# A change to a kernel

A Trainium2 kernel in Tile. Each change is traced through the code before it is run; then its result is given, and at the end why.

## The inputs

From the reference program:

~~~python
D_MODEL = 1024
BATCH = 1
SEQ = 256
DEPTH = 2
HEAD_DIM = 64
ROPE_THETA = 10000.0
RET_HEADS = 4
RET_DK = 64
RET_DV = 64
RET_CHUNK = 128
SWA_Q_HEADS = 6
SWA_KV_HEADS = 2
SWA_WINDOW = 128
SWA_BLOCK = 128
MLA_HEADS = 6
MLA_Q_RANK = 384
MLA_KV_RANK = 256
MLA_NOPE = 64
MLA_ROPE = 32
MLA_V = 64
MLA_BLOCK = 128
RET_W = RET_HEADS * RET_DV
SWA_W = SWA_Q_HEADS * HEAD_DIM
MLA_W = MLA_HEADS * MLA_V
D_MIX = RET_W + SWA_W + MLA_W
IN_SIZES = (
    RET_HEADS * RET_DK,
    RET_HEADS * RET_DK,
    RET_W,
    RET_W,
    SWA_Q_HEADS * HEAD_DIM,
    SWA_KV_HEADS * HEAD_DIM,
    SWA_KV_HEADS * HEAD_DIM,
    MLA_Q_RANK,
    MLA_KV_RANK,
    MLA_ROPE,
)
IN_COLS = sum(IN_SIZES)
N_EXPERTS = 16
N_GROUPS = 4
EXPERTS_PER_GROUP = N_EXPERTS // N_GROUPS
TOP_K = 2
D_EXPERT = 256
DEEPNORM_ALPHA = (2 * DEPTH) ** 0.25
DEEPNORM_BETA = (8 * DEPTH) ** -0.25
LN_EPS = 1e-5
RMS_EPS = 1e-6
NEG_INF = -1e30
DEPTH_2 = 1
N_ATTN_HEADS = 8
ATTN_WIDTH = N_ATTN_HEADS * HEAD_DIM
def setup_inputs(seed=0):
    out = dict(first_inputs(seed))
    for name, value in second_inputs(seed + 1).items():
        if name != "x":
            out[name + "_2"] = value
    return out
def setup_inputs(seed=0):
    import zlib
    import numpy as np
    out = dict(_drawn_inputs(seed))
    spreads = {}
    factors = {'ret_gn_w': 8.0,
     'swa_sinks': 8.0,
     'mla_q_norm_w': 5.343,
     'mla_kv_norm_w': 5.265,
     'norm1_g_2': 4.31,
     'conv_b_2': 6.33,
     'b_rg_2': 38.221,
     'b_ig_2': 32.626,
     'q_norm_g_2': 8.0,
     'k_norm_g_2': 8.0,
     'norm2_g_2': 9.439}
    for name, (base, spread) in spreads.items():
        noise = np.random.default_rng([zlib.crc32(name.encode()), seed]).standard_normal(out[name].shape)
        drawn = base * np.exp(spread * noise) if base else spread * noise
        out[name] = __import__('jax').numpy.asarray(drawn.astype(out[name].dtype))
    for name, factor in factors.items():
        out[name] = (out[name] * factor).astype(out[name].dtype)
    return out
~~~

## The kernel

This version passes the check below. Parts that the changes do not touch are left out, as marked.

~~~python
import math
from contextlib import ExitStack, nullcontext
import numpy as np
import concourse.bass as bass
import concourse.tile as tile
from concourse import mybir
from concourse._compat import with_exitstack
F32 = mybir.dt.float32
F32R = mybir.dt.float32r
BF = mybir.dt.bfloat16
I32 = mybir.dt.int32
AF = mybir.ActivationFunctionType
OP = mybir.AluOpType
AX = mybir.AxisListType
PSUM = bass.MemoryType.PSUM
P = 128
S = 256
D = 1024
KD = 8
DEPTH = 2
ALPHA = (2 * DEPTH) ** 0.25
LN_EPS = 1e-5
RMS_EPS = 1e-6
NEG = -1e30
CAP = 32
NE = 16
LIMIT = CAP
NU, NV, NH = 25, 17, 10
POOL_LO = {("wo", 2): (0, 2, 4, 6)}
HP = 100
DEEP = 2
ZB = "AB"
LOADS = 0
GELU = 1
MOE_U, MOE_V = 25, 7
ORD = 0
BY_TILE = True
ORDER2 = (4, 5, 6, 7, 0, 1, 2, 3)
AHEAD_MIX, AHEAD_MOE, AHEAD_IF, AHEAD_MLP = 12, 24, 10, 7
CST = {}
def _constants():
    cols = []
    def put(name, a):
        a = np.asarray(a, np.float64).reshape(P, -1)
        CST[name] = (sum(c.shape[1] for c in cols), a.shape[1])
        cols.append(a)
    r = np.arange(P)
    put("ident", np.eye(P))
    pos = np.arange(S, dtype=np.float64)
    def ang(d):
        inv = 10000.0 ** (-np.arange(0, d, 2, dtype=np.float64) / d)
        return pos[:, None] * inv[None, :]
    a32 = ang(32)
    c32 = np.concatenate([np.cos(a32), np.cos(a32)], 1)
    s32 = np.concatenate([-np.sin(a32), np.sin(a32)], 1)
    ii, jj = r[:, None], r[None, :]
    put("cos32", c32.reshape(2, P, 32).transpose(1, 0, 2))
    put("sin32", s32.reshape(2, P, 32).transpose(1, 0, 2))
    put("cosT", np.tile(c32.T, (4, 1)))
    put("sinT", np.tile(s32.T, (4, 1)))
    a64 = ang(64).reshape(2, P, 32).transpose(1, 0, 2)
    put("cos64", np.cos(a64))
    put("sin64", np.sin(a64))
    lg = np.log(1.0 - 2.0 ** (-5.0 - np.arange(4, dtype=np.float64)))
    rel = np.arange(S)[None, :] - r[:, None]
    dec = np.stack([np.where(rel >= 0, np.exp(np.maximum(rel, 0) * g), 0.0) * 0.125 for g in lg], 1)
    put("decay", dec)
    put("ntri", np.where(ii >= jj, -1.0, 0.0))
    put("slot", np.tile(np.where(np.arange(CAP) < LIMIT, np.arange(CAP) - 10000.0, 1.0), (P, 1)))
    return np.concatenate(cols, 1).astype(np.float32)
MASKS = ("m_causal", "m_prev", "m_stick", "before")
def _masks():
    r = np.arange(P)
    ii, jj = r[:, None], r[None, :]
    return np.concatenate([np.where(jj > ii, NEG, 0.0), np.where(jj <= ii, NEG, 0.0), np.where(ii >= jj, NEG, 0.0),
                           np.where(ii < jj, 1.0, 0.0)], 1).astype(np.float32)
_constants()
N_CST = sum(n for _, n in CST.values())
@with_exitstack
def tile_hybrid(ctx: ExitStack, tc: tile.TileContext, A, out, taps=None):
    nc = tc.nc
    PE, ACT, DVE, POOL = nc.tensor, nc.scalar, nc.vector, nc.gpsimd
    def pool(name, bufs, **kw):
        return ctx.enter_context(tc.tile_pool(name=name, bufs=bufs, **kw))
    cpool = pool("cpool", 1)
    sp = pool("sp", 1)
    psA = pool("psA", 4, space=PSUM)
    psB = pool("psB", 4, space=PSUM)
    count = [0]
    SIZES = {"u": (1024, NU), "v": (1024, NV), "h": (512, NH)}
    def st(shape, dt, tag, bufs=1):
        count[0] += 1
        name = f"{tag}_{count[0]}"
        if tag not in SIZES:
            return sp.tile(shape, dt, tag=tag, name=name, bufs=bufs)
        n, bufs = SIZES[tag]
        t = sp.tile([P, n], dt, tag=tag, name=name, bufs=bufs)
        dims = shape[1:]
        v = t[:, :math.prod(dims)]
        if len(dims) > 1:
            names = "abcd"[:len(dims)]
            v = v.rearrange(f"p ({' '.join(names)}) -> p {' '.join(names)}", **dict(zip(names, dims)))
        return v
    def bank(which):
        count[0] += 1
        p = psA if which == "A" else psB
        return p.tile([P, 512], F32, tag="ps" + which, name=f"ps{which}_{count[0]}")
    def dma(out_, in_):
        ins = nc.sync.dma_start(out=out_, in_=in_)
        if ORD:
            tc.keep_in_program_order(ins)
        return ins
    def late(ins):
        tc.keep_in_program_order(ins)
    def tap(name, aps):
        if taps and name in taps:
            for n, a in enumerate(aps):
                dma(taps[name][:, n, :], a)
    plan, spare, between, rows2 = [], set(), {}, {}
    def rows(ap, k0, n):
        return ap[k0 * P:(k0 + n) * P, :].rearrange("(j p) c -> p j c", p=P)
    def planned(name, ap, ks):
        k0 = 0
        for u, n in enumerate(ks):
            plan.append(((name, u), rows(ap, k0, n), n, ap.shape[-1]))
            k0 += n
    def plan_quad(l, q, part):
        es = range(4 * q, 4 * q + 4)
        for u in range(4 if part == "g" else 2):
            for e in es:
                if part == "g":
                    ap = rows(A["exp_w_gate_up"][l, e], 2 * u, 2)
                else:
                    ap = rows(A["exp_w_down"][l, e], 0, 2)[:, :, u * 512:u * 512 + 512]
                plan.append(((part, l, e, u), ap, 2, 512))
# ... lines 136 to 165 left out
    def pump(n=None):
        if n is not None:
            ahead[0] = n
        while len(loaded) < min(len(plan), taken[0] + ahead[0]):
            if len(loaded) in between:
                l = between.pop(len(loaded))
                rows2[l] = [bcast_row(A[n][l], D, "v") for n in ("ln2_g", "ln2_b")]
                if l == DEPTH - 1:
                    rows2[l].append(bcast_row(A["norm1_g_2"][0], D, "v"))
                else:
                    load_prm(l + 1)
            _, ap, a, b = plan[len(loaded)]
            t = st([P, a, b], F32, "v" if len(loaded) in spare else "u")
            dma(t, ap)
            loaded.append(t)
    def take(name):
        assert plan[taken[0]][0] == name, (plan[taken[0]][0], name)
        t = loaded[taken[0]] if taken[0] < len(loaded) else None
        taken[0] += 1
        pump()
        if t is None:
            t = loaded[taken[0] - 1]
        loaded[taken[0] - 1] = None
        return t
    ready = {}
    def unit_hi(name):
        raw = take(name)
        _, a, b = raw.shape
        hi, lo = st([P, a, b], F32R, "u"), st([P, a, b], F32R, "u")
        ready[name] = raw, hi, lo
        return ACT.copy(hi, raw)
    def unit_lo(name, eng):
        raw, hi, lo = ready[name]
        eng.tensor_tensor(lo, raw, hi.bitcast(F32), op=OP.subtract)
    def unit(name):
        if name not in ready:
            unit_hi(name)
            unit_lo(name, POOL if name[0] in POOL_LO and name[1] in POOL_LO[name[0]] else DVE)
        _, hi, lo = ready.pop(name)
        return [(hi[:, j, :], lo[:, j, :]) for j in range(hi.shape[1])]
    def units(name, n, prep=None):
        for u in range(n):
            if prep:
                prep(u)
            for w in unit((name, u)):
                yield w
    cst = cpool.tile([P, N_CST], F32, tag="cst", name="cst")
    def cv(name):
        o, n = CST[name]
        return cst[:, o:o + n]
    def load_cst(first, last):
        a, b = CST[first][0], sum(CST[last])
        return dma(cst[:, a:b], A["cst"][:, a:b])
    load_cst("ident", "sin32")
    xT0 = [st([P, 2, S], F32, "h") for _ in range(4)]
    for n in range(4):
# ... lines 222 to 224 left out
    def load_prm(l):
        prms.append(st([P, 384 + 256 + 256 + 12], F32, "v"))
        dma(prms[0][:, :902], A["prm"][l].partition_broadcast(P))
# ... lines 228 to 232 left out
    pump(12)
    ident = cv("ident")
    identB = cpool.tile([P, P], BF, tag="identB", name="identB")
    POOL.tensor_copy(identB, ident)
    masks = {}
    for n, m in enumerate(MASKS):
        masks[m] = cpool.tile([P, P], BF, tag=m, name=m)
        POOL.tensor_copy(masks[m], msk[:, n])
    onesB = cpool.tile([P, P], BF, tag="onesB", name="onesB")
    POOL.memset(onesB, 1.0)
    nones = cpool.tile([P, P], F32, tag="nones", name="nones")
    POOL.memset(nones, -1.0)
    mhalf = cpool.tile([P, 8], F32, tag="mhalf", name="mhalf")
    POOL.memset(mhalf, -0.5)
    krt = cpool.tile([P, 2, P], F32, tag="krt", name="krt")
    POOL.memset(krt, 0.0)
    gpad = cpool.tile([P, 2, 16], F32, tag="gpad", name="gpad")
    vpad = cpool.tile([P, 2, 24], F32, tag="vpad", name="vpad")
# ... lines 251 to 253 left out
    def bcast_row(src, n, tag):
        t = st([P, n], F32, tag)
        dma(t, src.partition_broadcast(P))
        return t
    rw = cpool.tile([P, KD, NE], F32, tag="rw", name="rw")
    rbias = cpool.tile([P, NE], F32, tag="rbias", name="rbias")
    rwg = cpool.tile([P, KD, 2 * DEPTH, NE], F32, tag="rwg", name="rwg")
    lnT = cpool.tile([P, 2, DEPTH, KD], F32, tag="lnT", name="lnT")
    rwb = cpool.tile([P, DEPTH, NE], F32, tag="rwb", name="rwb")
    def late_constants():
        late(load_cst("cos64", "slot"))
        late(dma(rw, A["router_w"].rearrange("(j p) c -> p j c", p=P)))
        late(dma(rbias, A["router_bias"].partition_broadcast(P)))
        late(dma(lnT, A["ln1_t"]))
        POOL.tensor_scalar(rbias, rbias, 0.5, None, op0=OP.add)
        for l in range(DEPTH):
            for n in range(2):
                POOL.tensor_tensor(rwg[:, :, 2 * n + l], rw, lnT[:, n, l, :, None].to_broadcast([P, KD, NE]), op=OP.mult)
    def router_constants():
        ps = bank("B")
        for k in range(KD):
            PE.matmul(ps[:, :4 * NE], nones, rwg[:, k].rearrange("p n e -> p (n e)"), start=k == 0, stop=k == KD - 1)
        pv = ps[:, :4 * NE].rearrange("p (n e) -> p n e", n=4)
        ACT.activation(rwb, pv[:, 2:4], AF.Copy, scale=-1.0)
        DVE.scalar_tensor_tensor(rwg[:, :, 0:2], pv[:, None, 0:2].to_broadcast([P, KD, 2, NE]), 1.0 / D, rwg[:, :, 0:2],
                                 op0=OP.mult, op1=OP.add)
    def rpow(dst, src):
        n = src.shape[-1]
        POOL.tensor_tensor(dst, src, mhalf[:, :n], op=OP.pow)
    def split_out(dst_hi, dst_lo, src):
        ACT.copy(dst_hi, src)
        DVE.tensor_tensor(dst_lo, src, dst_hi.bitcast(F32), op=OP.subtract)
    def transposed(src, i, emit):
        for hf in range(2):
            ps = bank("B")
            for b in range(4):
                k = hf * 4 + b
                PE.transpose(ps[:, b * P:(b + 1) * P], src[:, k * P:(k + 1) * P], ident)
            emit(hf, i, ps.rearrange("p (b t) -> p b t", b=4))
    def new_T():
        t = [(st([P, 4, S], F32R, "v"), st([P, 4, S], F32R, "v")) for _ in range(2)]
        return t, [(t[k // 4][0][:, k % 4, :], t[k // 4][1][:, k % 4, :]) for k in range(KD)]
    def make_xT(src, i, t):
        def emit(hf, i, ps):
            d = (slice(None), slice(None), slice(i * P, (i + 1) * P))
            split_out(t[hf][0][d], t[hf][1][d], ps)
        transposed(src, i, emit)
    def mm3(ps, a, b, first, last, **kw):
        (ah, al), (bh, bl) = a, b
        PE.matmul(ps, ah, bh, start=first, stop=False, **kw)
        PE.matmul(ps, ah, bl, start=False, stop=False, **kw)
        PE.matmul(ps, al, bh, start=False, stop=last, **kw)
    def tk(x, i):
        return x[0][:, i * P:(i + 1) * P], x[1][:, i * P:(i + 1) * P]
    def cl(w, a, b):
        return w[0][:, a:b], w[1][:, a:b]
    def tok_proj(xT, name, nu, n, prep=None, by_tile=False):
        res = [bank("A") for _ in range(2)]
        ws = units(name, nu, prep)
        if by_tile:
            ws = list(ws)
            for i in range(2):
                for k, w in enumerate(ws):
                    mm3(res[i][:, :n], tk(xT[k], i), w, k == 0, k == KD - 1)
        else:
            for k, w in enumerate(ws):
                for i in range(2):
                    mm3(res[i][:, :n], tk(xT[k], i), w, k == 0, k == KD - 1)
        return res
    def chan_proj(xT, name, nu, nf, emit):
        res = [bank("A") for _ in range(nf // 2)]
        kw = dict(skip_group_check=True)
        for k, w in enumerate(units(name, nu)):
            for f in range(nf):
                mm3(res[f // 2][:, (f % 2) * S:(f % 2 + 1) * S], cl(w, f * P, f * P + P), xT[k],
                    k == 0 and f % 2 == 0, k == KD - 1 and f % 2 == 1, **kw)
        for f2, ps in enumerate(res):
            emit(f2, ps.rearrange("p (f t) -> p f t", f=2))
    def out_proj(mixT, name, order, held, region=None, hook=None):
        acc = [[bank("A") for _ in range(2)] for _ in range(2)]
        ws = []
        def go(i, n, w, hfs=(0, 1)):
            for hf in hfs:
                mm3(acc[i][hf], tk(mixT[order[n]], i), cl(w, hf * 512, hf * 512 + 512), n == 0, n == KD - 1)
        for n, w in enumerate(units(name, KD)):
            if n < KD - held:
                go(0, n, w)
                go(1, n, w)
            else:
                ws.append((n, w))
        if hook:
# ... lines 345 to 353 left out
    HALF = [slice(0, 512), slice(512, 1024)]
    def residual(dst, resid, scale, acc, hf):
        c = HALF[hf]
        if scale == 1.0:
            DVE.tensor_tensor(dst[:, c], acc[hf], resid[:, c], op=OP.add)
        else:
            DVE.scalar_tensor_tensor(dst[:, c], resid[:, c], scale, acc[hf], op0=OP.mult, op1=OP.add)
    def ln_scale(bs):
        mv = st([P, 2], F32, "bn_m", 2)
        rs = st([P, 2], F32, "bn_r", 2)
        DVE.bn_aggr(mv, bs)
        POOL.tensor_scalar(rs[:, 0:1], mv[:, 1:2], LN_EPS, None, op0=OP.add)
        rpow(rs[:, 1:2], rs[:, 0:1])
        return mv[:, 0:1], rs[:, 1:2]
    def ln_stats(r):
        bs = st([P, 2, 6], F32, "bn_s", 2)
        for hf in range(2):
            DVE.bn_stats(bs[:, hf, :], r[:, HALF[hf]])
        return ln_scale(bs)
    def rms_scale(r):
        jk = st([P, 1024], F32, "v")
        ss = st([P, 3], F32, "rms_s", 2)
        ACT.activation(jk, r, AF.Square, accum_out=ss[:, 0:1])
        POOL.tensor_scalar(ss[:, 1:2], ss[:, 0:1], 1.0 / D, RMS_EPS, op0=OP.mult, op1=OP.add)
        rpow(ss[:, 2:3], ss[:, 1:2])
        return ss[:, 2:3]
    def rms_apply(r, scale, g):
        o = st([P, D], F32, "v")
        for c in HALF:
            DVE.scalar_tensor_tensor(o[:, c], r[:, c], scale, g[:, c], op0=OP.mult, op1=OP.mult)
        return o
    BLK = (slice(0, 128), slice(128, 384))
    def softmax_p(s, scale, sink):
# ... lines 387 to 390 left out
        for i in range(2):
            DVE.reduce_max(mx[:, i:i + 1], s[:, BLK[i]], axis=AX.X)
        if sink is None:
            DVE.tensor_scalar(nm, mx, -scale, None, op0=OP.mult)
        else:
            DVE.tensor_scalar(nm, mx, -scale, sink[1], op0=OP.mult, op1=OP.min)
        for i in range(2):
            ACT.activation(p[:, BLK[i]], s[:, BLK[i]], AF.Exp, bias=nm[:, i:i + 1], scale=scale,
                           accum_out=sm[:, i:i + 1])
        if sink is not None:
            es = st([P, 2], F32, "sm_e", 4)
            ACT.activation(es, nm, AF.Exp, bias=sink[0])
# ... lines 403 to 407 left out
    def transposed_p(p):
        ps = bank("B")
        pT = st([P, 384], F32, "h")
        for b in range(3):
            PE.transpose(ps[:, b * P:(b + 1) * P], p[:, b * P:(b + 1) * P], ident)
        ACT.copy(pT, ps[:, :384])
        return pT
    def weighted_v(pTs, vs, dst):
        ps = bank("B")
        for blk in range(2):
            for n in range(2):
                r = slice(64 * n, 64 * n + 64)
                if blk == 0:
                    PE.matmul(ps[r, 0:S], vs[n](0), pTs[n][:, 0:S], start=True, stop=False)
                else:
                    PE.matmul(ps[r, P:S], vs[n](1), pTs[n][:, S:384], start=False, stop=True)
        split_out(dst[0], dst[1], ps[:, :S])
    def run_heads(heads):
        ps, pTs = [], []
        for n in range(len(heads) + 1):
            if n < len(heads):
                ps.append(heads[n][0]())
            if n:
                pTs.append(transposed_p(ps[n - 1]))
                if n % 2 == 0:
                    weighted_v(pTs[-2:], [heads[n - 2][1], heads[n - 1][1]], heads[n - 1][2])
    def mix_layer(l, xT, prep=None):
# ... lines 435 to 441 left out
        mv = svm[:, 256:].rearrange("p (i c) -> p i c", i=2)
        with (tc.manual_schedule(engines={ACT.engine, DVE.engine}) if prep else nullcontext()):
            c0 = tok_proj(xT, ("c0", l), 4, 512, prep, BY_TILE and l > 0)
        cn = [st([P, 640], F32, "v") for _ in range(2)]
        ss = [st([P, 6], F32, "ml_s", 2) for _ in range(2)]
        for i in range(2):
# ... lines 448 to 450 left out
            rpow(ss[i][:, 4:5], ss[i][:, 2:3])
            ACT.copy(sv[:, i, :], c0[i][:, 384:512])
            DVE.scalar_tensor_tensor(cn[i][:, :384], c0[i][:, :384], ss[i][:, 4:5], cqg, op0=OP.mult, op1=OP.mult)
        c1 = tok_proj(xT, ("c1", l), 3, 320)
# ... lines 455 to 470 left out
        for dst, d0, k0, n in ((cq, 0, 0, 2), (cq, 2, 2, 1), (ck, 0, 3, 2)):
            ps = bank("B")
            for k in range(n):
                for i in range(2):
                    PE.transpose(ps[:, k * S + i * P:k * S + (i + 1) * P], cn[i][:, (k0 + k) * P:(k0 + k + 1) * P], ident)
            split_out(dst[0][:, d0:d0 + n, :], dst[1][:, d0:d0 + n, :], ps[:, :n * S].rearrange("p (k t) -> p k t", k=n))
        cqT = [(cq[0][:, k, :], cq[1][:, k, :]) for k in range(3)]
# ... lines 478 to 482 left out
        def sq_emit(f2, ps):
            if f2 == 0:
                ACT.copy(sqT[:, 0:2, :], ps)
            else:
                DVE.tensor_copy(skz[0:64, 0, :], ps[0:64, 1, :])
                DVE.tensor_copy(skz[64:128, 1, :], ps[64:128, 1, :])
                ACT.copy(sqT[:, 2, :], ps[:, 0, :])
        chan_proj(xT, ("c4", l), 4, 4, sq_emit)
        mqk = [[st([P, 3, S], F32, "v") for _ in range(2)] for _ in range(2)]
# ... lines 492 to 495 left out
        def nope(dst, cT, ws):
            ps = [bank("A") for _ in range(2)]
            for k, w in enumerate(ws):
                for f in range(3):
                    mm3(ps[f // 2][:, (f % 2) * S:(f % 2 + 1) * S], cl(w, f * P, f * P + P), cT[k],
                        k == 0 and f % 2 == 0, k == len(cT) - 1 and f > 0, **kw)
            for f0, n, p in ((0, 2, ps[0]), (2, 1, ps[1])):
                pv = p[:, :n * S].rearrange("p (f t) -> p f t", f=n)
                ACT.copy(dst[0][0:64, f0:f0 + n, :], pv[0:64])
                DVE.tensor_copy(dst[1][64:128, f0:f0 + n, :], pv[64:128])
        nope(mqk[0], cqT, units(("uqn", l), 2))
# ... lines 507 to 512 left out
        for b in range(2):
            t = st([P, 2, S], F32, "h")
            tb = cv("cosT" if b == 0 else "sinT")
            DVE.tensor_tensor(t[:96], ps2[b][:96].rearrange("p (f t) -> p f t", f=2),
                              tb[:96, None, :].to_broadcast([96, 2, S]), op=OP.mult)
            rp.append(t)
        for h in range(6):
            r = 32 * (h % 3)
            d = 64 if h % 2 == 0 else 32
            DVE.tensor_tensor(mqk[0][h % 2][d:d + 32, h // 2, :], rp[0][r:r + 32, h // 3, :], rp[1][r:r + 32, h // 3, :],
                              op=OP.add)
        wk = list(units(("ukv", l), 2))
        nope(mqk[1], ckT, [cl(w, 0, 384) for w in wk])
        ps = bank("B")
        for i in range(2):
            PE.transpose(ps[:, i * P:(i + 1) * P], krt[:, i, :], ident)
        ACT.copy(mqk[1][0][64:96], ps[64:96, None, :S].to_broadcast([32, 3, S]))
        DVE.tensor_copy(mqk[1][1][32:64], ps[32:64, None, :S].to_broadcast([32, 3, S]))
        for i in range(2):
            ps = bank("A")
            for k in range(2):
                mm3(ps[:, :384], tk(ckT[k], i), cl(wk[k], 384, 768), k == 0, k == 1)
            ACT.copy(mv[:, i, :], ps[:, :384])
        heads = []
        for f in range(3):
            for g in range(2):
                h = 3 * g + f
                def scores(f=f, g=g, h=h):
                    s = bank("B")
                    PE.matmul(s[:, 0:P], sqT[:, f, 0:P], skz[:, g, 0:P], start=True, stop=False)
                    PE.matmul(s[:, 0:P], identB, masks["m_causal"], start=False, stop=True)
                    PE.matmul(s[:, P:384], sqT[:, f, P:S], skz[:, g, :], start=True, stop=False)
                    PE.matmul(s[:, P:S], identB, masks["m_prev"], start=False, stop=False)
                    PE.matmul(s[:, S:384], identB, masks["m_causal"], start=False, stop=True)
                    return softmax_p(s, 0.125, (snk[:, h:h + 1], nsnk[:, h:h + 1]))
                heads.append((scores, lambda j, g=g: sv[:, j, g * 64:(g + 1) * 64], mix[f]))
        for h in range(6):
            def scores(h=h):
                q, k = mqk[0][h % 2][:, h // 2, :], mqk[1][h % 2][:, h // 2, :]
                s = bank("B")
                PE.matmul(s[:, 0:P], q[:, 0:P], k[:, 0:P], start=True, stop=False)
                PE.matmul(s[:, 0:P], identB, masks["m_causal"], start=False, stop=True)
                PE.matmul(s[:, P:384], q[:, P:S], k, start=True, stop=False)
                PE.matmul(s[:, S:384], identB, masks["m_causal"], start=False, stop=True)
                return softmax_p(s, 96.0 ** -0.5, None)
# ... lines 558 to 568 left out
        for i in range(2):
# ... lines 570 to 582 left out
            for b in range(4):
                PE.transpose(ps[:, b * P:(b + 1) * P], rf[:, b * P:(b + 1) * P], ident)
            pb = ps.rearrange("p (b t) -> p b t", b=4)
            ts_ = slice(i * P, (i + 1) * P)
            ACT.copy(rqT[:, :, ts_], pb[:, 0:2, :])
            DVE.tensor_copy(kz[0:64, 0:4:2, ts_], pb[0:64, 2:4, :])
            ACT.copy(kz[64:128, 1:4:2, ts_], pb[64:128, 2:4, :])
        c3 = tok_proj(xT, ("c3", l), 4, 512)
        rvg = st([P, 2, 2, 256], F32, "v")
        rv, rg = rvg[:, 0], rvg[:, 1]
        for i in range(2):
            th = st([P, 256], F32, "h")
            ACT.copy(rv[:, i, :], c3[i][:, 0:256])
            ACT.activation(th, c3[i][:, 256:512], AF.Tanh, scale=0.5)
            DVE.scalar_tensor_tensor(th, th, 1.0, c3[i][:, 256:512], op0=OP.add, op1=OP.mult)
# ... lines 598 to 622 left out
        DVE.reduce_sum(mu, ro8, axis=AX.X)
# ... lines 624 to 626 left out
        DVE.reduce_sum(va, o2, axis=AX.X)
# ... lines 628 to 631 left out
        DVE.tensor_tensor(ov, ov, rg, op=OP.mult)
        for f in range(2):
            ps = bank("B")
            for i in range(2):
                PE.transpose(ps[:, i * P:(i + 1) * P], ov[:, i, f * P:(f + 1) * P], ident)
            split_out(mix[6 + f][0], mix[6 + f][1], ps[:, :S])
        tap(f"ret{l}", [m[0].bitcast(F32) for m in mix[6:8]])
        return mix
    def router(l, mix, X, gb):
        zT = [st([P, 4, S], F32, "v") for _ in range(2)]
        Z = [st([P, D], F32, "v") for _ in range(2)]
# ... lines 643 to 646 left out
        def tl(tag, n=NE, dt=F32):
            return [st([P, n], dt, "ro_" + tag, 2) for _ in T2]
        lt, th, bi, sc, m8, rep, m8b = tl("lt"), tl("th"), tl("bi"), tl("sc"), tl("m8", 8), tl("rep", 8), tl("m8b", 8)
        eq, vr, sel, selB, ga, pos, gsum = (tl("eq", 4), tl("vr"), tl("sel"), tl("selB", dt=BF), tl("gat"), tl("pos"),
                                            tl("gsum", 2))
        two = [st([P, 4, 6], F32, "ro_two", 2) for _ in T2]
        ban = {}
        def added(i, hf, acc):
            residual(Z[i], X[i], ALPHA, acc[i], hf)
            DVE.bn_stats(bs[i][:, hf, :], Z[i][:, HALF[hf]])
        def turned(i, hf):
            ps = bank("B")
            for b in range(4):
                k = hf * 4 + b
                PE.transpose(ps[:, b * P:(b + 1) * P], Z[i][:, k * P:(k + 1) * P], ident)
            ACT.copy(zT[hf][:, :, i * P:(i + 1) * P], ps.rearrange("p (b t) -> p b t", b=4))
        def logits(i):
            if i == 0:
                ban["lg"] = bank("B")
            lgi = ban["lg"][:, i * NE:(i + 1) * NE]
            for k in range(KD):
                PE.matmul(lgi, zT[k // 4][:, k % 4, i * P:(i + 1) * P], rwg[:, k, l, :], start=k == 0, stop=k == KD - 1)
        def normed(i):
            mean, rstd = stats[i]
            zh, zl = [st([P, D], F32R, "v") for _ in T2]
            zhl.append((zh, zl))
            for c in HALF:
                DVE.tensor_scalar(Z[i][:, c], Z[i][:, c], mean, rstd, op0=OP.subtract, op1=OP.mult)
                ACT.copy(zh[:, c], Z[i][:, c])
            for c in HALF:
                POOL.tensor_tensor(zl[:, c], Z[i][:, c], zh[:, c].bitcast(F32), op=OP.subtract)
        def chosen(i):
# ... lines 679 to 681 left out
            DVE.scalar_tensor_tensor(bi[i], th[i], 0.5, rbias, op0=OP.mult, op1=OP.add)
            b4, t = bi[i].rearrange("p (g a) -> p g a", g=4), two[i]
            DVE.tensor_tensor(t[:, :, 0:2], b4[:, :, 0:2], b4[:, :, 2:4], op=OP.add)
            DVE.tensor_tensor(t[:, :, 2:5], b4[:, :, 0:3], b4[:, :, 1:4], op=OP.add)
# ... lines 686 to 698 left out
        def ranked(i):
            if i == 0:
                ban["rk"] = bank("A")
            rk = ban["rk"][:, 32 * i:32 * i + 32]
            PE.matmul(rk[:, 0:16], masks["before"], selB[i], start=True, stop=True)
            PE.matmul(rk[:, 16:32], onesB, selB[i], start=True, stop=True)
            DVE.scalar_tensor_tensor(pos[i], sel[i], -10000.0, rk[:, 0:16], op0=OP.mult, op1=OP.add)
            sl = st([P, NE, CAP], F32R, "h")
            big = [P, NE, CAP]
            DVE.tensor_tensor(sl, pos[i][:, :, None].to_broadcast(big), cv("slot")[:, None, :].to_broadcast(big),
                              op=OP.is_equal)
            sel1.append(sl)
        def gates(i):
            DVE.tensor_scalar(sc[i], th[i], 0.5, 0.5, op0=OP.mult, op1=OP.add)
            DVE.tensor_tensor(ga[i], sel[i], sc[i], op=OP.mult)
            DVE.reduce_sum(gsum[i][:, 0:1], ga[i], axis=AX.X)
            DVE.reciprocal(gsum[i][:, 1:2], gsum[i][:, 0:1])
            DVE.tensor_scalar(ga[i], ga[i], gsum[i][:, 1:2], None, op0=OP.mult)
            DVE.reduce_max(cnt[:, i:i + 1], ban["rk"][:, 32 * i + 16:32 * i + 32], axis=AX.X)
        XG, X1 = [], []
        SW = NE // 2 * CAP
        def new_inputs():
            XG[:] = [st([P, 2, 2, SW], F32, "v") for _ in range(KD // 2)]
        def gather(half, i, k, ps):
            c = slice(k * P, (k + 1) * P)
            oh = sel1[i][:, 8 * half:8 * half + 8, :]
            for n in T2:
                PE.matmul(ps, zhl[i][n][:, c], oh, start=n == 0, stop=n == 1)
        def scaled(dst, k, ps, eng):
            g, b = lnT[:, 0, l, k:k + 1], lnT[:, 1, l, k:k + 1]
            if eng is DVE:
                DVE.tensor_scalar(dst, ps, g, b, op0=OP.mult, op1=OP.add)
            else:
                ACT.activation(dst, ps, AF.Identity, scale=g, bias=b)
        def second_half():
            new_inputs()
            for k in range(KD):
                ps = bank("AB"[k % 2])
                for i in T2:
                    gather(1, i, k, ps[:, i * SW:(i + 1) * SW])
                scaled(XG[k // 2][:, k % 2], k, ps.rearrange("p (t s) -> p t s", t=2), (ACT, DVE)[k % 2])
            for i in T2:
                X1.append(st([P, D], F32, "v"))
                POOL.tensor_tensor(X1[i], zhl[i][0].bitcast(F32), zhl[i][1].bitcast(F32), op=OP.add)
                for n, op in enumerate((OP.mult, OP.add)):
                    POOL.tensor_tensor(X1[i], X1[i], gb[n], op=op)
        def hook(i, hf, acc):
            added(i, hf, acc)
            if (i, hf) == (0, 1):
                stats.append(ln_scale(bs[0]))
            elif (i, hf) == (1, 0):
                turned(0, 0)
                turned(0, 1)
                normed(0)
        region = tc.manual_schedule(engines={PE.engine, ACT.engine, DVE.engine, POOL.engine})
        out_proj(mix, ("wo", l), range(8), 4, region, hook)
        with tc.manual_schedule(engines={PE.engine, ACT.engine, DVE.engine, POOL.engine}):
            turned(1, 0)
            logits(0)
            turned(1, 1)
            stats.append(ln_scale(bs[1]))
            chosen(0)
            logits(1)
            normed(1)
            ranked(0)
            new_inputs()
            pump(MOE_U + MOE_V)
            chosen(1)
            for i in T2:
                later = []
                for n in range(KD // 2):
                    ps = bank("AB"[n % 2])
                    for j in range(2):
                        gather(0, i, 2 * n + j, ps[:, j * SW:(j + 1) * SW])
                    for j in range(2):
                        later.append((XG[n][:, j, i, :], 2 * n + j, ps[:, j * SW:(j + 1) * SW]))
                    if i == 0:
                        if n < 3:
                            for a in later:
                                scaled(*a, ACT)
                            later = []
                        if n == 2:
                            ranked(1)
                            gates(0)
                            gates(1)
                    else:
                        for a, eng in zip(later, (DVE, ACT)):
                            scaled(*a, eng)
                        later = []
                for a in later:
                    scaled(*a, DVE)
            sg = [st([P, NE, CAP], F32, "h") for _ in T2]
            for i in T2:
                POOL.tensor_tensor(sg[i], sel1[i].bitcast(F32), ga[i][:, :, None].to_broadcast([P, NE, CAP]), op=OP.mult)
            cint = st([P, 1], I32, "ro_ci")
            DVE.tensor_tensor(cnt[:, 2:3], cnt[:, 0:1], cnt[:, 1:2], op=OP.max)
            DVE.tensor_copy(cint, cnt[:, 2:3])
        most = nc.values_load(cint[0:1, 0:1], min_val=0, max_val=S)
        return X1, XG, second_half, sg, (ga, pos, most)
    def way_back(sg):
        gsl = st([P, 2, 4], F32, "ro_gsl")
        back = st([P, 2, 4, P], F32R, "v")
        for i in range(2):
            ps = bank("B")
            for q in range(4):
                PE.transpose(ps[:, q * P:(q + 1) * P], sg[i][:, 4 * q:4 * q + 4].rearrange("p e s -> p (e s)"), ident)
            pv = ps.rearrange("p (q t) -> p q t", q=4)
            DVE.reduce_sum(gsl[:, i], pv, axis=AX.X)
            DVE.tensor_scalar(back[:, i], pv, 0.0, None, op0=OP.not_equal)
        DVE.tensor_scalar(gsl, gsl, 0.5, None, op0=OP.mult)
        return gsl, back
    def swiglu(hp, gate, a):
        th = st([P, 256], F32, "h")
        ACT.activation(th, hp[:, 0:256], AF.Tanh, scale=0.5)
        DVE.scalar_tensor_tensor(th, th, 1.0, hp[:, 0:256], op0=OP.add, op1=OP.mult)
        DVE.scalar_tensor_tensor(a, hp[:, 256:512], gate, th, op0=OP.mult, op1=OP.mult)
    def transposed_a(a):
        ps = bank("B")
        aT = st([P, 2, P], F32, "h")
        for k in range(2):
            PE.transpose(ps[:, k * P:(k + 1) * P], a[:, k * P:(k + 1) * P], ident)
        ACT.copy(aT, ps[:, :256].rearrange("p (k s) -> p k s", k=2))
        return aT
    def experts(l, X1, XG, second_half, sg, route, params, gb2):
        T2 = range(2)
        def up(q):
            hp = [bank("B") for _ in T2]
            for u in range(4):
                w = [take(("g", l, 4 * q + e, u)) for e in range(4)]
                for j in range(2):
                    k = 2 * u + j
                    for i in T2:
                        for e in range(4):
                            c = (4 * (q % 2) + e) * CAP
                            PE.matmul(hp[i][32 * e:32 * e + 32, :], XG[u][:, j, i, c:c + CAP], w[e][:, j, :],
                                      start=k == 0, stop=k == KD - 1)
            return hp
        def gated(q, hp):
            a = [st([P, 256], F32, "h") for _ in T2]
            for i in T2:
                swiglu(hp[i], gsl[:, i, q:q + 1], a[i])
            return a
        def product(w, aT):
            yp = bank("B")
            for k in range(2):
                for e in range(4):
                    PE.matmul(yp[32 * e:32 * e + 32, :], aT[:, k, 32 * e:32 * e + 32], w[e][:, k, :], start=k == 0, stop=k == 1)
            y = [st([P, 512], F32R, "h") for _ in T2]
            split_out(y[0], y[1], yp)
            return y
        def returned(q, i, hf, y):
            for n in T2:
                PE.matmul(acc[i][hf], back[:, i, q, :], y[n], start=q == 0 and n == 0, stop=q == 3 and n == 1)
        def down(q, a):
            aT = [transposed_a(a[i]) for i in T2]
            for hf in T2:
                w = [take(("d", l, 4 * q + e, hf)) for e in range(4)]
                ys = [product(w, aT[i]) for i in T2]
                for i in T2:
                    returned(q, i, hf, ys[i])
        def last(w, a, added):
            aT = [transposed_a(a[i]) for i in T2]
            order = [(i, hf) for hf in T2 for i in T2]
            ys = []
            for n in range(6):
                if n < 4:
                    ys.append(product(w[order[n][1]], aT[order[n][0]]))
                if n > 1:
                    i, hf = order[n - 2]
                    returned(3, i, hf, ys[n - 2])
                    added(i, hf)
        hp = up(0)
        gsl, back = way_back(sg)
        a = gated(0, hp)
        for q in range(4):
            if q == 1:
                pump(16 + AHEAD_IF)
            b = gated(q + 1, up(q + 1)) if q < 3 else None
            if q == 0:
                second_half()
                acc = [[bank("A") for _ in range(2)] for _ in range(2)]
            if q == 2:
                moe_dense(l, X1, *route)
                params()
                pump(AHEAD_IF)
            if q < 3:
                down(q, a)
                a = b
        w = [[take(("d", l, 12 + e, hf)) for e in range(4)] for hf in T2]
        norm = second_norm(l, X1, acc, gb2)
        with tc.manual_schedule(engines={ACT.engine, DVE.engine, POOL.engine}):
            last(w, a, next(norm))
            return next(norm)
    def moe_dense(l, X, gat, pos, most):
        with tc.If(most > LIMIT):
            xF = [st([P, 4, S], F32, "v") for _ in range(2)]
            def emit(hf, i, ps):
                ACT.copy(xF[hf][:, :, i * P:(i + 1) * P], ps)
            for i in range(2):
                transposed(X[i], i, emit)
                DVE.scalar_tensor_tensor(gat[i], pos[i], LIMIT - 10000.0, gat[i], op0=OP.is_ge, op1=OP.mult)
            with tc.For_i(0, NE, 1) as e:
                eg = A["exp_w_gate_up"][l, bass.ds(e, 1)].rearrange("o (j p) c -> p (o j) c", p=P)
                ed = A["exp_w_down"][l, bass.ds(e, 1)].rearrange("o (j p) c -> p (o j) c", p=P)
                wg = [st([P, 2, 512], F32, "v") for u in range(4)]
                wd = [st([P, 1, D], F32, "v") for u in range(2)]
                for u in range(4):
                    dma(wg[u], eg[:, 2 * u:2 * u + 2, :])
                for u in range(2):
                    dma(wd[u], ed[:, u:u + 1, :])
                for i in range(2):
                    t = slice(i * P, (i + 1) * P)
                    hp = bank("B")
                    for k in range(KD):
                        PE.matmul(hp, xF[k // 4][:, k % 4, t], wg[k // 2][:, k % 2, :], start=k == 0, stop=k == KD - 1)
                    a = st([P, 256], F32, "h")
                    gh = st([P, 1], F32, "e_g", 2)
                    DVE.tensor_scalar(gh, gat[i][:, 0:1], 0.5, None, op0=OP.mult)
                    swiglu(hp, gh, a)
                    aT = transposed_a(a)
                    for c in HALF:
                        yp = bank("B")
                        for k in range(2):
                            PE.matmul(yp, aT[:, k, :], wd[k][:, 0, c], start=k == 0, stop=k == 1)
                        DVE.scalar_tensor_tensor(X[i][:, c], yp, 1.0 / ALPHA, X[i][:, c], op0=OP.mult, op1=OP.add)
                    nx = st([P, NE], F32, "ro_nx", 2)
                    DVE.tensor_copy(nx[:, 0:NE - 1], gat[i][:, 1:NE])
                    DVE.tensor_copy(nx[:, NE - 1:NE], gat[i][:, 0:1])
                    DVE.tensor_copy(gat[i], nx)
    def second_norm(l, X1, acc, gb):
        nxt = ("c0", l + 1) if l < DEPTH - 1 else ("vv", 2)
        final = l == DEPTH - 1
        tt, xT = new_T()
        r = [st([P, D], F32, "v") for _ in range(2)]
        o = [st([P, D], F32, "v") for _ in range(2)]
        bs = [st([P, 2, 6], F32, "bn_s", 2) for _ in range(2)]
        stats = []
        g, b = gb[3:5] if final else gb[0:2]
        def added(i, hf):
            residual(r[i], X1[i], ALPHA, acc[i], hf)
            if (i, hf) != (1, 1):
                DVE.bn_stats(bs[i][:, hf, :], r[i][:, HALF[hf]])
            if (i, hf) == (0, 1):
                stats.append(ln_scale(bs[0]))
                unit_hi((nxt, 0))
                unit_lo((nxt, 0), POOL)
        def normed(i, hf):
            c = HALF[hf]
            DVE.scalar_tensor_tensor(o[i][:, c], r[i][:, c], stats[i][0], g[:, c], op0=OP.subtract, op1=OP.mult)
            DVE.scalar_tensor_tensor(o[i][:, c], o[i][:, c], stats[i][1], b[:, c], op0=OP.mult, op1=OP.add)
            ps = bank("B")
            for n in range(4):
                k = hf * 4 + n
                PE.transpose(ps[:, n * P:(n + 1) * P], o[i][:, k * P:(k + 1) * P], ident)
            return ps.rearrange("p (b t) -> p b t", b=4)
        def halved(i, hf, ps):
            d = (slice(None), slice(None), slice(i * P, (i + 1) * P))
            split_out(tt[hf][0][d], tt[hf][1][d], ps)
        sc = [st([P, 4], F32, "rms_s", 2) for _ in range(2)]
        def standard(i):
            mean, rstd = stats[i]
            POOL.tensor_scalar(sc[i][:, 3:4], mean, -1.0, rstd, op0=OP.mult, op1=OP.mult)
            ACT.activation(r[i], r[i], AF.Identity, scale=rstd, bias=sc[i][:, 3:4])
        def whole(i):
            for n, op in enumerate((OP.mult, OP.add)):
                POOL.tensor_tensor(r[i], r[i], gb[n], op=op)
        def scale(i):
            t = sc[i]
            ACT.activation(o[i], r[i], AF.Square, accum_out=t[:, 0:1])
            POOL.tensor_scalar(t[:, 1:2], t[:, 0:1], 1.0 / D, RMS_EPS, op0=OP.mult, op1=OP.add)
            rpow(t[:, 2:3], t[:, 1:2])
            POOL.tensor_scalar(t[:, 3:4], t[:, 2:3], t[:, 2:3], 1.0 / 64, op0=OP.mult, op1=OP.mult)
        yield added
        ps = [normed(0, hf) for hf in range(2)]
        unit_hi((nxt, 1))
        DVE.bn_stats(bs[1][:, 1, :], r[1][:, HALF[1]])
        stats.append(ln_scale(bs[1]))
        halved(0, 0, ps[0])
        unit_lo((nxt, 1), DVE)
        halved(0, 1, ps[1])
        unit_hi((nxt, 2))
        unit_lo((nxt, 2), POOL)
        ps = [normed(1, 0)]
        unit_hi((nxt, 3))
        if final:
            standard(0)
            whole(0)
        halved(1, 0, ps[0])
        ps.append(normed(1, 1))
        unit_lo((nxt, 3), DVE)
        halved(1, 1, ps[1])
        if final:
            standard(1)
            scale(0)
            whole(1)
            scale(1)
            yield r, xT, sc
        else:
            yield o, xT, None
    def second_params():
        qg = st([P, 2], F32, "qkg")
        spl = st([P, 6, 4], F32, "spl")
        for n, nm in enumerate(("q_norm_g_2", "k_norm_g_2")):
            for b in range(2):
                late(dma(qg[64 * b:64 * b + 64, n:n + 1], A[nm].rearrange("o d -> d o")))
# ... lines 1004 to 1027 left out
    def first_x(n):
        d = (slice(None), slice(2 * (n % 2), 2 * (n % 2) + 2), slice(None))
        split_out(tt[n // 2][0][d], tt[n // 2][1][d], xT0[n])
    for l in range(DEPTH):
        pump(AHEAD_MIX)
        mix = mix_layer(l, xT, first_x if l == 0 else None)
        if l == 0:
            X = [st([P, D], F32, "v") for _ in range(2)]
# ... lines 1036 to 1038 left out
        gb = [bcast_row(A[n][l], D, "v") for n in ("ln1_g", "ln1_b")]
        X, XG, second_half, sg, route = router(l, mix, X, gb)
        if l == DEPTH - 1:
            params = second_params()
        gb2 = []
        def more():
            gb2[:] = rows2.pop(l)
            if l == DEPTH - 1:
                for n in range(2):
                    gb2.append(st([P, D], F32, "v"))
                    POOL.tensor_tensor(gb2[-1], gb2[n], gb2[2], op=OP.mult)
        X, xT, scale = experts(l, X, XG, second_half, sg, route, more, gb2)
        tap(f"x2_{l}", X)
    def mix_second(hT, params, scale):
# ... lines 1053 to 1058 left out
        def scale_row():
            ps = bank("B")
            for i in range(2):
                dg = st([P, P], F32, "h")
                POOL.tensor_scalar(dg, ident, scale[i][:, 2:3], -1.0, op0=OP.mult, op1=OP.mult)
                PE.matmul(ps[:, i * P:(i + 1) * P], nones, dg, start=True, stop=True)
            ACT.copy(srow, ps[:, :S])
        def scaled(dst):
            def emit(f2, ps):
                if dst is u0 and f2 == 0:
                    scale_row()
                DVE.tensor_tensor(dst[:, 2 * f2:2 * f2 + 2, :], ps, srow[:, None, :].to_broadcast([P, 2, S]), op=OP.mult)
            return emit
        u0 = st([P, 4, S], F32, "v")
        chan_proj(hT, ("xl", 2), 4, 4, scaled(u0))
# ... lines 1074 to 1087 left out
        def gate(n):
            for c2_ in range(2):
                ps = bank("B")
                for f in range(2):
                    c = 2 * c2_ + f
                    PE.matmul(ps[:, f * S:(f + 1) * S], gw[:, 4 * n + c, :], u[:, c, :], start=True, stop=True)
                for f in range(2):
                    c = 2 * c2_ + f
                    ACT.activation(gt[n][:, c, :], ps[:, f * S:(f + 1) * S], AF.Tanh, bias=hb[:, c, n:n + 1], scale=0.5)
# ... lines 1097 to 1116 left out
        def turned_heads(name, ns):
            for i in range(2):
                ps = bank("B")
                for b in range(4):
                    PE.transpose(ps[:, b * P:(b + 1) * P], ns[i][:, b * P:(b + 1) * P], ident)
                pb = ps.rearrange("p (b t) -> p b t", b=4)
                t = slice(i * P, (i + 1) * P)
                if name == "q":
                    ACT.activation(qT[:, :, t], pb, AF.Copy, scale=qg[:, 0:1])
                else:
                    for b in range(2):
                        r = slice(64 * b, 64 * b + 64)
# ... lines 1129 to 1139 left out
        DVE.scalar_tensor_tensor(a2, a2, 1.0, gt[0], op0=OP.add, op1=OP.mult)
        DVE.scalar_tensor_tensor(gt[1], gt[1], 1.0, u, op0=OP.add, op1=OP.mult)
        lru_act = ACT.activation(a2, a2, AF.Sqrt)
        DVE.scalar_tensor_tensor(gt[1], gt[1], 0.5, a2, op0=OP.mult, op1=OP.mult)
# ... lines 1144 to 1151 left out
        tc.add_manual_dep(both.ins, lru_act.ins.name, mybir.DependencyInfo(mybir.DependencyClass.NoSync,
                          mybir.DependencyReason.DATA), reason="its table is another")
        def gelu():
            ge = st([P, 4, S], F32, "v")
# ... lines 1156 to 1168 left out
        def first():
            return tc.high_priority(HP) if HP else nullcontext()
        def head(h):
            f, kk = h // 2, kz[h % 2][:, h // 2, :]
# ... lines 1173 to 1184 left out
        def head_w(z, sps):
            PE.matmul(z[:, 0:S], cv("ntri"), sps[:, 0:S], start=False, stop=False, **kw)
            PE.matmul(z[:, P:S], nones, sps[:, S:384], start=False, stop=False, **kw)
            PE.matmul(z[:, S:384], cv("ntri"), sps[:, S:384], start=False, stop=True, **kw)
            wT = st([P, 384], F32, "h")
            ACT.activation(wT, z[:, :384], AF.Exp)
            return wT
# ... lines 1192 to 1214 left out
        for hf in range(2):
# ... lines 1216 to 1220 left out
    def mlp_up(g, ws):
        ps = bank("B")
        for k, w in enumerate(ws):
            for f in range(2):
                mm3(ps[:, f * S:(f + 1) * S], cl(w, f * P, f * P + P), hT[k], k == 0 and f == 0, k == KD - 1 and f == 1,
                    skip_group_check=True)
        return ps
    def mlp_act(ps):
        rl = st([P, 2, S], F32, "h")
        uh = st([P, 2, S], F32R, "h")
        ul = st([P, 2, S], F32R, "h")
        ACT.activation(rl, ps.rearrange("p (f t) -> p f t", f=2), AF.Relu)
        DVE.tensor_tensor(rl, rl, rl, op=OP.mult)
        split_out(uh, ul, rl)
        return uh, ul
    def mlp_down(g, uT, ws):
        for i in range(2):
            for f in range(2):
                for hf in range(2):
                    mm3(acc[i][hf], tk((uT[0][:, f, :], uT[1][:, f, :]), i), cl(ws[f], hf * 512, hf * 512 + 512),
                        g == 0 and f == 0, g == 15 and f == 1)
    uw = list(units(("up", 0), 2))
    ps = mlp_up(0, uw)
# ... lines 1244 to 1256 left out
        for hf in range(2):
            residual(y, X2[i], 1.0, acc[i], hf)
            dma(out[i * P:(i + 1) * P, HALF[hf]], y[:, HALF[hf]])
_INS = ['x', 'w_in', 'ret_gn_w', 'swa_sinks', 'mla_q_norm_w', 'mla_kv_norm_w', 'mla_w_uq', 'mla_w_ukv', 'w_out',
        'ln1_g', 'ln1_b', 'router_w', 'router_bias', 'exp_w_gate_up', 'exp_w_down', 'ln2_g', 'ln2_b', 'norm1_g_2',
        'w_in_2', 'w_rg_2', 'w_ig_2', 'q_norm_g_2', 'k_norm_g_2', 'w_out_2', 'norm2_g_2', 'w_up_2', 'w_down_2']
def _cols():
    o = np.cumsum([0, 256, 256, 256, 256, 384, 128, 128, 384, 256, 32])
    rq, rk, rv, rg, sq, sk, sv, cq, ckv, kr = [np.arange(o[i], o[i + 1]) for i in range(10)]
    sq = sq.reshape(2, 3, 64).transpose(1, 0, 2).reshape(-1)
    return np.concatenate([cq, sv, ckv, kr, np.roll(kr, 16), sq, sk, rq, rk, rv, rg])
def _arrays(inputs):
# ... lines 1269 to 1282 left out
    ln = np.stack([np.asarray(inputs["ln1_g"]), np.asarray(inputs["ln1_b"])])
    a["ln1_t"] = np.ascontiguousarray(ln.reshape(2, DEPTH, KD, P).transpose(3, 0, 1, 2))
    a["x_t"] = np.ascontiguousarray(a["x"].T.reshape(KD, P, S).transpose(1, 0, 2))
    a["prm"] = np.concatenate([a.pop(n) for n in ("mla_q_norm_w", "mla_kv_norm_w", "ret_gn_w", "swa_sinks")], 1)
    a["cst"] = _constants()
    a["msk"] = _masks()
    return a
def kernel(**inputs):
    import concourse.bacc as _bacc
    from concourse.bass_utils import run_bass_kernel_spmd as _run
    nc = _bacc.Bacc("TRN2", target_bir_lowering=False, num_devices=1)
    arrays = {f"in_{n}_dram": a for n, a in _arrays(inputs).items()}
    aps = {n[3:-5]: nc.dram_tensor(n, a.shape, mybir.dt.from_np(a.dtype), kind="ExternalInput").ap()
           for n, a in arrays.items()}
    out = nc.dram_tensor("out_0_dram", (S, D), F32, kind="ExternalOutput").ap()
    with tile.TileContext(nc) as tc:
        tile_hybrid(tc, aps, out)
    r = _run(nc, [arrays], core_ids=[0])
    return r.results[0]["out_0_dram"].reshape(1, S, D)
~~~

## The check

Each version is built for the chip and then run in the instruction-level simulator with its race detector on. The run must end, and the outputs must be finite and agree with the reference within bounds. A version can fail by a data race, a semaphore race, a deadlock, NaN or inf, wrong values, a read of memory that it has not written, or a refusal by the build. The simulator fills memory that was never written with NaN and refuses most reads of bytes that still belong to an earlier tile. Tile gives a tile its slot at its first write; tiles of one tag take their slots in the order in which the code first writes them, while other ready work may be reordered; a deadlock over slots is found when the kernel is built. The race detector takes semaphore waits and drains, with what follows from them, as order. Queue order serves between TensorE's matmuls and transposes, except in the row-tile case below; on another engine it does not order a compute instruction's write after an earlier compute instruction's read, whatever the distance. It also counts as data races, when nothing orders them, two engines on one PSUM bank and 32-partition quadrant, reads included; two matmuls from different row tiles of one tiling mode into one bank and quadrant; and two Pool instructions in which different Q7 cores both read or both write the same 16 partitions, the cores being counted from each operand's start partition. A wait on an engine's compute instruction covers its earlier compute instructions. Most reads of SBUF or PSUM bytes last written under another tensor's name are refused, padding included.

## Change 1, to the kernel above

~~~diff
--- before.py
+++ after.py
@@ -35,6 +35,7 @@
 MOE_U, MOE_V = 25, 7
 ORD = 0
 BY_TILE = True
+FALL = 3, 2
 ORDER2 = (4, 5, 6, 7, 0, 1, 2, 3)
 AHEAD_MIX, AHEAD_MOE, AHEAD_IF, AHEAD_MLP = 12, 24, 10, 7
 CST = {}
@@ -824,6 +825,8 @@
         def up(q):
             hp = [bank("B") for _ in T2]
             for u in range(4):
+                if (q, u) == FALL:
+                    moe_dense(l, X1, *route)
                 w = [take(("g", l, 4 * q + e, u)) for e in range(4)]
                 for j in range(2):
                     k = 2 * u + j
@@ -878,7 +881,6 @@
                 second_half()
                 acc = [[bank("A") for _ in range(2)] for _ in range(2)]
             if q == 2:
-                moe_dense(l, X1, *route)
                 params()
                 pump(AHEAD_IF)
             if q < 3:
~~~

### Trace

1. Hunk by hunk.
- Hunk 1 adds `FALL = 3, 2`, a Python tuple. It touches no memory.
- Hunk 2 calls `moe_dense(l, X1, *route)` inside `up(q)` at (3, 2), before the u=2 takes. It touches tag "v" (`xF`, `wg`, `wd`), tag "h", the "B" banks, `X1`, `gat`, `pos` and `most`.
- Hunk 3 removes the call at q == 2. `params()` and `pump(AHEAD_IF)` stay.

2. Is the call made exactly once per layer? `up(0)` runs first. The loop then calls `up(1)`, `up(2)` and `up(3)` at q=0, 1 and 2, through `gated(q + 1, up(q + 1)) if q < 3`. Only `up(3)` at u=2 matches `FALL`, so there is one call for l=0 and one for l=1. It comes after `second_half()` of q=0, so `X1` has both entries. Closed by that order.

3. Do the values change? The dense block alters `X1` and `gat`. `up(3)` reads `XG` and weights, and `gated` reads `gsl`, which `way_back(sg)` computed earlier. `X1` is next read by `residual(r[i], X1[i], ALPHA, acc[i], hf)`, still later. `gat` and `pos` have no printed reader between the old and new places. The results match on both branches.

4. PSUM. `hp = [bank("B") for _ in T2]` is written at u=0 and u=1, k=0..3, and stays open over the `If`. Two of the four B slots are held, and `acc` holds four A banks. Inside the block, `transposed` takes one B bank per half. Each loop trip takes `hp`, `ps`, `yp` and `yp` in sequence, each released after its reader, so two free slots can serve all of them. Does another `start` clear the open sums? The Trainium skill's PSUM page limits `first_mm` clearing to the bank and quadrants written. The dense tiles lie in other banks, and the k=4..7 matmuls with `start=False` still accumulate in the outer `hp`.

5. Tag "h" has ten slots. Outside the block the two `a` tiles of quad 2 live. The old place held the four tiles of `a` and `b`. Inside, `th`, `a` and `aT` come in sequence, so pressure falls.

6. Tag "v" has 17 slots. Live across the new place:
- `X1` 2 and `back` 1.
- `XG[2]` and `XG[3]`, 2, still needed by u=2 and u=3. `XG[0]` and `XG[1]` were last read at u=0 and u=1.
- At most 3 from `between` (two rows, plus either `norm1_g_2` or `prm`).
- The dense block: `xF` 2 + `wg` 4 + `wd` 2 = 8.

The sum is 16 of 17, against 14 at the old place. One slot remains for a prefetched unit in "v". `second_params` is partly left out, so any "v" tile there cannot be counted.

7. Do prefetched weights break that margin? Per layer there are 64 "g" and 32 "d" units. At the new place 64 + 8 = 72 are taken (40 before q=1, 16 in `up(2)`, 8 in `down(1)`, 8 in `up(3)`). With ahead 26, 98 are loaded. The outstanding window is 72..97: 8 g, 16 d and 2 of the next phase. At the old place it was 80..105. Both hold 26 tiles against `NU` = 25, so one tile must sit in "v" or wait for a slot. The `spare` assignment is in omitted lines. The initial `pump(MOE_U + MOE_V)` suits 25 u + 7 v with `zhl` 4, `XG` 4 and `gb` 2: 17. That suggests the seven spares lie in the first 32 units, used before `second_half`. One spare in window 72..97 gives exactly 17; none, or two, could stop the build on slots. The printed lines show no such cycle.

8. Do the remaining weights arrive safely? Tiles already loaded stay live through the `If`. The later u=2 and u=3 takes call `pump()` after it and raise loaded from 98 to 106. A `between` load in that range would also come later, yet before `rows2.pop(l)` in `params()`. Names and plan order are unchanged, so the `take` assertion holds.

9. Ordering of the new accesses. In-block writes of `X1` follow the Pool writes of `second_half` through tracked tile dependencies. No manual region encloses `up(3)`. DVE reads and PE writes of one B tile are ordered by Tile's waits, so no shared bank arises without a wait.

10. Weighing. Values, PSUM and "h" close. The riskiest access is the dense block's eight "v" tiles beside `XG[2:4]`, closed at 16 of 17 by the sum in step 6, with the spare slots of step 7 the open margin. A slot deadlock is the likeliest failure, but the forecast is a pass.

Verdict before the run: it passes the check (chance of passing: 60 in 100).

### Result

The version deadlocked.

~~~text
DeadlockException: Deadlock detected!
Tile psB_536_2342 (needed by I-2339, BassTileConditionalBlock from kernel.py::895) is waiting for a slot of tag 'psB' of pool 'psB' (bufs=4); only 2 of that tag's slots are held (by psB_521_2283, psB_522_2284), but this control-flow block can't start until as many are free as its body uses.
Tile u_571_2488 (needed by I-2489, InstDMACopy from kernel.py::110) is waiting for a slot of tag 'u' of pool 'sp' (bufs=25); all of that tag's slots are held by u_491_2167, u_492_2169, u_501_2207, u_502_2209, u_503_2211, u_504_2213, u_511_2245, u_512_2247, u_513_2249, u_514_2251, u_523_2285, u_524_2287, u_525_2289, u_526_2291, u_527_2309, u_528_2311, u_532_2319, u_533_2321, u_564_2458, u_565_2460, u_566_2462, u_567_2464, u_568_2482, u_569_2484, u_570_2486.
If the tiles on a line above must be live at the same time, raise bufs= for their tag or give some of them another tag.
  line 1300, in kernel: with tile.TileContext(nc) as tc:
~~~

## Trying a fix

The first line names `psB_536_2342`, first B tile of the `tc.If` body: the block waits because `psB_521_2283` and `psB_522_2284` hold two of four slots, and its body uses more than two. Step 4 counted successive tiles and missed that rule. The held pair is the `hp` of `up(3)`, written at u=0. Its readers in `gated(3)` first write `th`, a tag "h" tile that comes after the block's "h" tiles in code order, so `hp` and the block wait on each other. `FALL = 3, 2` sets this off. The second line's `u_571_2488`, with all 25 "u" slots held, is a load numbered after the block, and it likely follows the stall. With the block's body unchanged, the call must precede the first write to `hp`; u=0 does that and stays inside `up(3)`, whereas u=1 or u=3 would not.

~~~diff
--- before.py
+++ after.py
@@ -36,5 +36,5 @@
 ORD = 0
 BY_TILE = True
-FALL = 3, 2
+FALL = 3, 0
 ORDER2 = (4, 5, 6, 7, 0, 1, 2, 3)
 AHEAD_MIX, AHEAD_MOE, AHEAD_IF, AHEAD_MLP = 12, 24, 10, 7
~~~

At (3, 0) the two `hp` tiles have no slots yet, and earlier B tiles have readers before the block, so four can become free. Tag "v" is the risk: `X1` 2, `back` 1, `XG` 4 and the body's 8 make 15 of 17. The tile numbers suggest that the three `between` rows load only at u=1, after the block. Tiles of `second_params` or spares in "v" could still exceed two, but a pass is likelier. Chance of passing: 71 in 100.

The patched version passed the check.

The run confirms that the call at (3, 0) builds and agrees with the reference; it was not run on a chip. It does not test u=1 or u=3, or show how many "v" slots stayed free, which rests on left-out lines. That the call "must precede the first write to `hp`" holds only inside `up(3)` and with the block's body unchanged: a place after the reads in `gated(3)`, as before the change, also builds. The patch cures the fault: the block no longer stands between the first write to `hp` and its reads in `gated(3)`. It gives up the place at u=2, so `up(3)` now begins after the block, with all four `XG` tiles still live.

## Why change 1 failed

The rule that decides the case is in the message: a control-flow block "can't start until as many are free as its body uses", so a bank whose readers must wait for the block counts against it. Before the change, `b = gated(q + 1, up(q + 1)) if q < 3 else None` stood ahead of the call at q == 2, so the sums of `up(3)` had been read and their banks could be freed before the block.

On a chip. The build stops while the instructions are being ordered, so no program exists and nothing reaches a chip.

The trace in hindsight. Step 4 went wrong. It reached the right place, with two of four B slots held over the `If`, then wrote "each released after its reader, so two free slots can serve all of them". That judged the block as straight code, though it is scheduled as one unit. The printed body asks for B banks in `transposed` (two per `i`), `hp`, `transposed_a` and two `yp` per `i`. Setting the body's demand against the two free slots at entry was the check to make.

Step 6 summed the body's "v" tiles at entry, but no such sum was made for "psB". Step 5 counted "h" slots and stopped there; the order of first writes in that tag also puts `gated(3)` behind the block. The count of 72 in step 7 is right: 48 from the first three `up` calls, 16 from `down(0)` and `down(1)`, and 8 from the first half of `up(3)`. Step 10 repeated the error in "Values, PSUM and "h" close", which is false for PSUM, and ranked "v" above the banks.

To carry over. When a Tile `If` block is moved to a point where tiles stay live across it, count for each tag, PSUM included, the slots its body uses for tiles first written inside it against those that can become free before entry. A body may reuse its slots, as the twelve B tiles printed here share at most four, but for tiles first written inside it, it cannot start on fewer free slots than it uses.
